# A change to a kernel

A Trainium2 kernel in raw Bass. Each change is traced through the code before it is run; then its result is given, and at the end why.

## The inputs

From the reference program:

~~~python
D_MODEL = 2048
BATCH = 1
SEQ = 256
DEPTH = 2
CHUNK = 64
Q_BLOCK = 128
ROPE_THETA = 500000.0
NORM_EPS = 1e-6
NEG_INF = -1e30
PLE_DIM = 256
HEAD_DIM = 128
A_HEADS = 6
A_Q_RANK = 384
A_KV_RANK = 256
A_NOPE = 128
A_ROPE = 64
A_V = 128
A_WIDTH = A_HEADS * A_V
B_HEADS = 5
B_WIDTH = B_HEADS * HEAD_DIM
IDX_HEADS = 8
IDX_DIM = 64
TOPK_MAX = 256
C_HEADS = 5
C_QK = 64
C_V = 128
C_WIDTH = C_HEADS * C_V
D_MIX = A_WIDTH + B_WIDTH + C_WIDTH
IN_SPLITS = (A_Q_RANK, A_KV_RANK, A_ROPE, A_WIDTH,
             B_WIDTH, B_WIDTH, B_WIDTH, IDX_HEADS * IDX_DIM, IDX_DIM, IDX_HEADS, B_WIDTH,
             C_HEADS * 2 * C_QK, C_HEADS * 2 * C_QK, C_WIDTH, C_WIDTH)
D_IN = sum(IN_SPLITS)
DEPTH_2 = 1
CTX_LEN = 256
GRID_W = 64
CHUNK_2 = 128
EPS = 1e-6
ADA_CHUNKS = 6
R_HEADS = 8
R_DK = 64
R_DV = 128
R_QK = R_HEADS * R_DK
R_WIDTH = R_HEADS * R_DV
ROPE_BASE = 10000.0
M_HEADS = 4
M_DK = 128
M_DV = 256
M_QK = M_HEADS * M_DK
M_WIDTH = M_HEADS * M_DV
M_CONV = 3
P_HEADS = 8
def setup_inputs(seed=0):
    out = dict(first_inputs(seed))
    for name, value in second_inputs(seed + 1).items():
        if name != "x":
            out[name + "_2"] = value
    return out
def setup_inputs(seed=0):
    import zlib
    import numpy as np
    out = dict(_drawn_inputs(seed))
    spreads = {}
    factors = {'q_norm_g': 8.0,
     'kv_norm_g': 8.0,
     'lam_k1': 3.21,
     'subln_g': 4.242,
     'norm1_g_2': 3.548,
     'norm2_g_2': 3.113,
     'final_g_2': 2.819}
    for name, (base, spread) in spreads.items():
        noise = np.random.default_rng([zlib.crc32(name.encode()), seed]).standard_normal(out[name].shape)
        drawn = base * np.exp(spread * noise) if base else spread * noise
        out[name] = jnp.asarray(drawn.astype(out[name].dtype))
    for name, factor in factors.items():
        out[name] = (out[name] * factor).astype(out[name].dtype)
    return out
~~~

## The kernel

This version passes the check below. Parts that the changes do not touch are left out, as marked.

~~~python
from contextlib import ExitStack
import numpy as np
import concourse.bass as bass
from concourse import mybir
F32 = mybir.dt.float32
F32R = mybir.dt.float32r
I32 = mybir.dt.int32
U32 = mybir.dt.uint32
ALU = mybir.AluOpType
ACT = mybir.ActivationFunctionType
AX_X = mybir.AxisListType.X
P = 128
# ... lines 13 to 15 left out
KT = D // P
# ... lines 17 to 20 left out
DEPTH = 2
# ... lines 22 to 24 left out
A_Q, A_KV, A_ROPE, A_HEADS, HD = 384, 256, 64, 6, 128
B_HEADS, C_HEADS, IDX_HEADS, IDX_DIM, C_QK = 5, 5, 8, 64, 64
# ... lines 27 to 40 left out
WI0 = GC0 + C_HEADS * HD
ZW = WI0 + IDX_HEADS
N_SEL = 64
MIX0 = (GA0, GB0, GC0)
MIXW = (A_HEADS * HD, B_HEADS * HD, C_HEADS * HD)
R_HEADS, R_DK, R_DV = 8, 64, 128
# ... lines 47 to 55 stand in the diff
STREAM += [("kv", 2, 4), ("mvmk", 1, 4), ("mqrq", 1, 4), ("rgmo", 2, 2), ("merge", 6, 0),
           ("out2", 2, 2), ("query", 2, 4), ("experts", GROUPS, 0)]
PAIR0, EVAC0, _pair, _evac = {}, {}, 0, 0
for _n, _p, _e in STREAM:
    PAIR0[_n], EVAC0[_n] = _pair, _evac
# ... lines 61 to 71 stand in the diff
C_N1 = C_KVN + DEPTH * 2
C_N2 = C_N1 + KT
C_CONV = C_N2 + KT
C_SILU = C_CONV + 3 * 8
NCOLS = C_SILU + 2 * KT
B_SUB = 0
B_MGB = B_SUB + DEPTH * HD
B_RDEC = B_MGB + 16
NBC = B_RDEC + 16
def build_program(nc, t):
    ctx = ExitStack()
    with ctx:
        def sb(name, shape, dt=F32):
            return ctx.enter_context(nc.sbuf_tensor(name, shape, dt))
        def sem(name):
            return ctx.enter_context(nc.semaphore(name))
        def two_views(name, shape):
            with nc.sbuf_tensor(name, shape, F32) as plain:
# ... lines 90 to 100 left out
        trig = sb("trig", [P, 2, NT, 32])
# ... lines 102 to 111 left out
        ps = ctx.enter_context(nc.psum_tensor("ps", [P, 8, 512], F32))
# ... lines 113 to 115 left out
        wtail = wsmall[:, 0:256].rearrange("p (l k n) -> p l k n", l=DEPTH, k=KT)
        mod_rows = wsmall[:, 256:768]
        wgates = wsmall[:, 256:512].rearrange("p (k n) -> p k n", k=KT)
# ... lines 119 to 149 left out
        consts_p = sem("consts_p")
        aux = sem("aux")
# ... lines 152 to 176 left out
        def split_act(sc, c, js):
# ... lines 178 to 180 left out
        def split_dve(dve, c, js):
# ... lines 182 to 184 left out
        def stream_split(eng, split, name, n_pairs, evacuate=None, looped=True, ends=False):
            def chunk(i, par):
                c = (i, 2 * PAIR0[name] + par, ADA_BEFORE[name])
                nxt = (i, c[1] + 1, c[2])
                split(eng, c, (3,))
                if not (ends and par == 1 and isinstance(i, int) and i == n_pairs - 1):
                    split(eng, nxt, range(3))
                if evacuate is not None:
                    eng.wait_ge(piece_used[3], place(c, 1, 1))
                    evacuate(i, par)
            if looped:
                with eng.Fori(0, n_pairs - ends) as i:
                    for par in range(2):
                        chunk(i, par)
                if ends:
                    for par in range(2):
                        chunk(n_pairs - 1, par)
            else:
                for i in range(n_pairs):
                    for par in range(2):
                        chunk(i, par)
        def stream_pe(pe, name, n_pairs, evacs, lhs, M=P, tiles=NT):
            base, e0 = PAIR0[name], EVAC0[name]
# ... lines 208 to 220 left out
            if base == 0 and e0 == 0:
                body(0)
                with pe.Fori(1, n_pairs) as i:
                    body(i)
            else:
                with pe.Fori(0, n_pairs) as i:
# ... lines 227 to 234 stand in the diff
                    pe.wait_ge(ada_rows, a)
                pe.wait_ge(piece_full[j], 16 * (ada_place(a) + 1))
                for q in range(PIECE_KT):
                    k = PIECE_KT * j + q
                    mm = pe.matmul(ps[32 * q:32 * q + 2, bank, :], cols[:, C_SILU + 2 * k:C_SILU + 2 * k + 2],
                                   ring[:, j, q * CHUNK:(q + 1) * CHUNK], start=(j == 0), stop=(j == 3), tile_position=(0, 32 * q))
# ... lines 241 to 248 left out
        def ada_act(sc, a, bank):
            sc.wait_ge(piece_used[3], ada_place(a) + 1)
            if a >= 1:
                sc.wait_ge(ada_turned, a)
            for q in range(4):
                c = sc.copy(mod_rows[32 * q:32 * q + 2, :], ps[32 * q:32 * q + 2, bank, :])
            c.then_inc(ada_rows, 1)
        def ada_dve(dve, a, bank):
            dve.wait_ge(ada_turned, a + 1)
            dve.tensor_copy(adac[:, 4 * a:4 * a + 4, :], ps[:, bank, 0:8].rearrange("p (b r) -> p b r", r=2)).then_inc(ada_done, 1)
# ... lines 259 to 286 left out
        def rms_act(act_, k, sources, n, have_sums=False):
            if not have_sums:
                for c, (src, width, junk) in enumerate(sources):
# ... lines 290 to 299 left out
        def rope(dve, x1, x2, heads, half, tmp, out1=None, out2=None):
            cs, sn = (trig[:, f, :, 0:32:32 // half].unsqueeze(2).to_broadcast([P, NT, heads, half]) for f in range(2))
# ... lines 302 to 306 left out
            dve.tensor_tensor(x1 if out1 is None else out1, a, b, ALU.subtract)
# ... lines 308 to 331 left out
        def keys(s):
# ... lines 333 to 338 left out
        for l in range(DEPTH):
# ... lines 340 to 342 left out
        MIXED0 = {l: l * len(UNITS["C"]) for l in range(DEPTH)}
# ... lines 344 to 355 left out
        def attend_pe(pe, m, l, between=()):
            u0, us = UNIT0[m, l], UNITS[m]
            subs = 2 if m == "C" else 1
            def scores(u):
                hd, s = us[u]
                nk, _ = keys(s)
# ... lines 362 to 378 left out
            def turn(u):
                _, s = us[u]
# ... lines 381 to 409 left out
        def attend_act(act_, m, l):
            u0, us = UNIT0[m, l], UNITS[m]
            def probs(u):
                _, s = us[u]
                nk, _ = keys(s)
# ... lines 415 to 425 left out
            def turned(u):
                _, s = us[u]
# ... lines 428 to 437 left out
        def attend_dve(dve, m, l):
# ... lines 439 to 441 left out
            def logits(u):
                _, s = us[u]
                nk, m0 = keys(s)
# ... lines 445 to 456 left out
            def mix(u):
                _, s = us[u]
                nk, _ = keys(s)
# ... lines 460 to 491 left out
                    sums(u - 1)
        STAGES = [("setup", 0), ("angles", 0)]
        for l in range(DEPTH):
            STAGES += [("norm", l), ("turn_in", l), ("split_in", l), ("project", l), ("prep_a", l), ("turn_a", l), ("heads_a", l),
                       ("values_a", l), ("turn_ar", l), ("attend_a", l), ("prep_b", l), ("turn_b", l), ("turn_idx", l),
                       ("index", l), ("select", l), ("attend_b", l), ("prep_c", l), ("turn_c", l), ("attend_c", l),
# ... lines 498 to 504 stand in the diff
            "soft", "experts_of", "turn_sel", "spread", "experts", "final2")]
        FULL_OF = {"turn_in": 8, "split_in": 2, "turn_a": 3, "heads_a": 8, "values_a": 4, "turn_ar": 2, "turn_b": 5,
                   "turn_idx": 3, "index": 6, "turn_c": 5, "turn_mix": 8, "turn_h": 8, "embed": 8,
                   "head_norm": 4, "experts_of": 4, "turn_x": 8, "turn_ctx": 8, "gates": 4, "gate_rows": 4, "gate_back": 3, "turn_r": 6,
                   "turn_y": 8, "turn_m": 8, "turn_2": 8, "key_scores": 8, "turn_sel": 3}
        full, _f = [], 0
        for name, _ in STAGES:
            full.append(_f)
            _f += FULL_OF.get(name, 0)
        RMS_OF = {"norm": (1, 1), "prep_a": (1, 1), "norm_c": (1, 0), "final1": (1, 1), "norm_x": (1, 1),
                  "head_norm": (1, 0), "norm_2": (1, 1), "final2": (1, 1)}
        rms_k, rms_s, _k, _s = [], [], 0, 0
        for name, _ in STAGES:
            rms_k.append(_k)
            rms_s.append(_s)
            _k += RMS_OF.get(name, (0, 0))[0]
            _s += RMS_OF.get(name, (0, 0))[1]
# ... lines 522 to 538 left out
        def idx_src(s, k):
            return zt[:, s, QI0 + k * P:][:, 0:P] if k < 4 else kid[:, s, :]
        aux_at, _a = {}, 0
        for l in range(DEPTH):
            for what, n in (("a", 2), ("ple", 2)):
                _a += n * 16
# ... lines 545 to 551 stand in the diff
            return lambda k: area[:, k * TOK:(k + 1) * TOK]
        high_in, high_mix, high_2 = tiles_of(r2_r), tiles_of(z_r[:, 8192:12288]), tiles_of(act_r[:, 4096:8192])
        zt_r = z_r[:, :].rearrange("p (t n) -> p t n", t=NT)
        def high_x(k):
            return (act_r[:, 8192 + k * TOK:] if k < 9 else zt_r[:, 1, 6144 + (k - 9) * TOK:] if k < 13
                    else zt_r[:, 1, 4096 + (k - 13) * TOK:])[:, 0:TOK]
# ... lines 558 to 566 left out
        RK, RV, MV, RQ, RG, MO, RAW = 0, 512, 1536, 2560, 3072, 4096, 5120
# ... lines 568 to 571 left out
        dist = zt[:, 0, RAW:RAW + 2048].rearrange("p (d i n) -> p d i n", d=2, i=4)
# ... lines 573 to 575 left out
        b_ada = r2[:, 4096:4096 + 6 * KT]
# ... lines 577 to 610 left out
        SPLITS = {"split_in": [(xT, xT_r, high_in)], "split_mix": [(xT, xT_r, high_mix)], "split_h": [(xT, xT_r, high_mix)],
                  "split_xc": [(xT, xT_r, high_x), (cT, cT_r, high_c)], "split_xy": [(xT, xT_r, high_mix), (yT, yT_r, high_y)],
                  "split_m": [(xT, xT_r, high_2)], "split_2": [(xT, xT_r, high_2)]}
        high0, _h = [], 0
        for name, _ in STAGES:
            high0.append(_h)
            _h += KT * len(SPLITS.get(name, ()))
# ... lines 618 to 632 left out
        def expert_chunk(g, off, up):
            base = 2 * PAIR0["experts"]
            if not up:
                return (g * 2, base + 2 * off - 1, ADA_CHUNKS) if not (isinstance(g, int) and 2 * g + off == 0) else (0, base, ADA_CHUNKS)
            if isinstance(g, int) and 2 * g + off == GROUPS - 1:
                return (0, base + 2 * GROUPS - 1, ADA_CHUNKS)
            return (g * 2, base + 2 * off + 2, ADA_CHUNKS)
# ... lines 640 to 666 left out
        block = ctx.enter_context(nc.Block())
        @block.sync
        def _(sp):
# ... lines 670 to 682 left out
        def _(pool):
            for n, (name, l) in enumerate(STAGES):
                begin(pool, n)
                if name == "setup":
                    pool.dma_start(sti[:, 0:NT], t["positions"]).then_inc(consts_p, 16)
                    pool.dma_start(bc[:, :], t["bc"].partition_broadcast(P)).then_inc(consts_p, 16)
                    pool.dma_start(wsmall[:, 0:256], t["wtail"]).then_inc(consts_p, 16)
                    pool.dma_start(z[:, 0:32], t["inv_freq"].partition_broadcast(P)).then_inc(consts_p, 16)
                    pool.dma_start(z[:, 512:1024], t["lam"].partition_broadcast(P)).then_inc(consts_p, 16)
# ... lines 692 to 697 left out
                elif name == "project" and l == 0:
                    pool.dma_start(w_uq, t["w_uq"][0].rearrange("(k p) n -> p k n", p=P)).then_inc(aux, 16)
                    pool.dma_start(w_ukv, t["w_ukv"][0].rearrange("(k p) n -> p k n", p=P)).then_inc(aux, 16)
                elif name == "attend_a":
                    pool.dma_start(w_ple, t["w_ple"][l].rearrange("(k p) n -> p k n", p=P)).then_inc(aux, 16)
                    pool.dma_start(pT, t["pT"][l].rearrange("(k p) n -> p k n", p=P)).then_inc(aux, 16)
                elif name == "gate" and l + 1 < DEPTH:
                    pool.dma_start(w_uq, t["w_uq"][l + 1].rearrange("(k p) n -> p k n", p=P)).then_inc(aux, 16)
# ... lines 706 to 716 stand in the diff
                    pool.dma_start(dist.rearrange("p d i n -> p (d i n)"), t["dist"]).then_inc(aux, 16)
                elif name == "turn_m":
                    pool.dma_start(keysT.rearrange("p b n -> p (b n)"), t["keysT"]).then_inc(aux, 16)
                elif name == "spread":
                    for b in range(2):
                        pool.wait_ge(sp_stored[b], 8 * (TOK // SB))
# ... lines 723 to 732 left out
                elif name == "final2":
                    pool.dma_start(act[:, 4096:4096 + D], t["final_g2"].partition_broadcast(P)).then_inc(aux, 16)
                end(pool, "pool")
        @block.tensor
        def _(pe):
            def xTk(s, k):
                return xT[:, k, s * P:(s + 1) * P]
            for n, (name, l) in enumerate(STAGES):
# ... lines 741 to 743 left out
                elif name == "split_in":
# ... lines 745 to 753 left out
                elif name == "heads_a":
                    pe.wait_ge(aux, aux_at["a", l])
# ... lines 756 to 772 left out
                elif name == "values_a":
                    for j in range(2):
                        for s in range(NT):
                            for k in range(2):
                                mm = pe.matmul(ps[:, 2 * j + s, 0:384], ckvT[:, k, s * P:(s + 1) * P],
                                               w_ukv[:, k, 768 + j * 384:768 + (j + 1) * 384], start=(k == 0), stop=(k == 1))
                            mm.then_inc(pe_full, 1)
                elif name == "turn_ar":
# ... lines 781 to 788 stand in the diff
                    turn_pe(pe, turn_ab_src("B"), blocks=10)
                elif name == "turn_c":
                    turn_pe(pe, turn_ab_src("C"), blocks=10)
                elif name == "turn_idx":
                    turn_pe(pe, idx_src, blocks=5)
                elif name == "index":
# ... lines 795 to 813 left out
                elif name == "embed":
                    pe.wait_ge(aux, aux_at["ple", l])
# ... lines 816 to 821 left out
                elif name == "gate":
                    stream_pe(pe, f"gate{l}", 2, 2, lambda s, k: pair_of(high_mix, xT_r, s, k))
                elif name == "ada":
                    for a in range(ADA_CHUNKS - ADA_LEFT, ADA_CHUNKS):
                        ada_turn(pe, a - 1, 7)
                        ada_pe(pe, a, 6)
                    ada_turn(pe, ADA_CHUNKS - 1, 7)
                elif name == "turn_x":
                    turn_pe(pe, lambda s, k: ztiles(s)[:, k * P:(k + 1) * P])
                elif name == "turn_ctx":
# ... lines 832 to 834 left out
                elif name == "gates":
                    pe.wait_ge(aux, aux_at["wgates"])
                    for s in range(4):
                        src = (xT if s < 2 else cT)
                        for k in range(KT):
                            mm = pe.matmul(ps[:, s, 0:16], src[:, k, (s % 2) * P:(s % 2 + 1) * P], wgates[:, k, :],
                                           start=(k == 0), stop=(k == KT - 1))
                        mm.then_inc(pe_full, 1)
                elif name == "gate_rows":
                    for dk in range(4):
                        for i, s in enumerate((2, 3, 0, 1)):
# ... lines 846 to 858 left out
                elif name == "kv":
                    stream_pe(pe, "kv", 2, 4, lambda s, k: pair_of(high_x, xT_r, s, k) if s < 2 else pair_of(high_c, cT_r, s - 2, k), tiles=4)
                elif name in ("mvmk", "mqrq", "query"):
                    for i in range(2 if name == "query" else 1):
                        for par in range(2):
                            chunk = 2 * (PAIR0[name] + i) + par
# ... lines 865 to 924 left out
                elif name == "mlstm":
# ... lines 926 to 939 left out
                    def out(v):
# ... lines 941 to 945 left out
                        for s in range(NT):
                            see = [i for i in range(4) if i < 2 or (i - 2 <= s if d == 0 else i - 2 >= s)]
                            for what in range(2):
                                for i in see:
                                    vals = ones[:, 0:1] if what else (czt if i < 2 else zt)[:, i % 2, MV + hd * M_DV:MV + (hd + 1) * M_DV]
                                    dst = ps[:, 6 + s, M_DV:M_DV + 1] if what else ps[:, 6 + s, 0:M_DV]
# ... lines 952 to 961 left out
                elif name == "merge":
                    for n4 in range(4):
                        for which in range(3):
                            c = 3 * n4 + which
                            chunk = 2 * PAIR0["merge"] + c
# ... lines 967 to 1015 left out
                elif name == "experts":
# ... lines 1017 to 1046 left out
                    up(0, 1)
                    with pe.Fori(1, GROUPS // 2 - 1) as g:
                        down(g, 1)
                        up(g, 0)
                        down(g, 2)
                        up(g, 1)
# ... lines 1053 to 1060 stand in the diff
                end(pe, "pe")
        @block.scalar
        def _(sc):
            for n, (name, l) in enumerate(STAGES):
                begin(sc, n)
                f0 = full[n]
                if name == "angles":
                    sc.activation(trig[:, 1, :, :], z[:, 128:192].rearrange("p (t n) -> p t n", t=NT), ACT.Sin)
                    sc.activation(trig[:, 0, :, :], z[:, 192:256].rearrange("p (t n) -> p t n", t=NT), ACT.Sin)
                    sc.activation(st[:, 64:68], st[:, 68:72], ACT.Exp)
                    sc.activation(cols[:, C_SILU:C_SILU + 2 * KT], cols[:, C_SILU:C_SILU + 2 * KT], ACT.Silu)
                    split_act(sc, (0, 0, 0), range(3))
                elif name == "norm":
# ... lines 1074 to 1080 left out
                elif name == "project":
                    stream_split(sc, split_act, f"in{l}", 7, lambda i, par:
                                 sc.copy(zt[:, 0, bass.ds(i * 1024 + par * CHUNK, CHUNK)], ps[:, par * 2, :]).then_inc(evac[par], 1), ends=True)
                elif name == "prep_a":
# ... lines 1085 to 1098 left out
                elif name == "values_a":
# ... lines 1100 to 1105 left out
                elif name in ("attend_a", "attend_b", "attend_c"):
# ... lines 1107 to 1111 left out
                elif name == "index":
# ... lines 1113 to 1122 left out
                elif name == "norm_c":
                    rms_act(sc, rms_k[n], None, NT * C_HEADS, have_sums=True)
                elif name == "turn_mix":
                    turn_evac(sc, "act", f0, lambda k: xT[:, k, :])
                elif name == "turn_h":
                    turn_evac(sc, "act", f0, lambda k: xT[:, k, :])
                elif name == "embed":
                    for c in range(4):
# ... lines 1131 to 1137 stand in the diff
                        if c >= 2:
# ... lines 1139 to 1152 stand in the diff
                    turn_evac(sc, "act", f0, lambda k: xT[:, k, :], scale=lambda k: modc[:, 0, k:k + 1],
                              bias=lambda k: adac[:, k, 0:1])
                elif name == "turn_ctx":
                    turn_evac(sc, "act", f0, lambda k: cT[:, k, :], scale=lambda k: modc[:, 1, k:k + 1],
                              bias=lambda k: adac[:, k, 1:2])
                elif name == "gates_exp":
# ... lines 1159 to 1163 left out
                elif name == "kv":
# ... lines 1165 to 1167 left out
                    stream_split(sc, split_act, "kv", 2, out_kv, looped=False)
                elif name == "mvmk":
# ... lines 1170 to 1177 left out
                    stream_split(sc, split_act, "mvmk", 1, out_m, looped=False)
                elif name == "mqrq":
# ... lines 1180 to 1188 left out
                    stream_split(sc, split_act, "mqrq", 1, out_q, looped=False)
                elif name == "rgmo":
# ... lines 1191 to 1193 left out
                    stream_split(sc, split_act, "rgmo", 2, out_g, looped=False)
# ... lines 1195 to 1201 left out
                elif name == "retention":
                    sc.wait_ge(aux, aux_at["dist"])
                    for u in range(2 * R_HEADS):
# ... lines 1205 to 1207 left out
                        for d in range(2):
                            last = sc.activation(work[:, 2 * (u % 2) + d, :].rearrange("p (i n) -> p i n", i=2), dist[:, d, 2 * half:2 * half + 2, :],
# ... lines 1210 to 1223 left out
                elif name == "merge":
                    for n4 in range(4):
                        for which in range(3):
                            c = 2 * PAIR0["merge"] + 3 * n4 + which
                            split_act(sc, (0, c, ADA_CHUNKS), (3,))
                            split_act(sc, (0, c + 1, ADA_CHUNKS), range(3))
                            if which == 0 and n4 >= 1:
                                sc.wait_ge(mg_sum, n4)
                            if which < 2:
                                sc.wait_ge(piece_used[3], c + ADA_CHUNKS + 1)
# ... lines 1234 to 1243 left out
                elif name == "out2":
                    stream_split(sc, split_act, "out2", 2)
                elif name == "query":
# ... lines 1247 to 1249 left out
                    stream_split(sc, split_act, "query", 2, out_query, looped=False)
# ... lines 1251 to 1272 left out
                elif name == "experts":
                    def next_down(g, off):
                        split_act(sc, expert_chunk(g, off - 1, 1), range(3))
                        gelu(g, off)
                        split_act(sc, expert_chunk(g, off - 1, 1), (3,))
# ... lines 1278 to 1282 left out
                    split_act(sc, expert_chunk(0, 0, 0), (3,))
                    split_act(sc, expert_chunk(0, 1, 0), range(3))
                    gelu(0, 0)
                    split_act(sc, expert_chunk(0, 1, 0), (3,))
                    next_down(0, 1)
                    split_act(sc, expert_chunk(0, 2, 0), range(4))
                    next_down(0, 2)
                    split_act(sc, expert_chunk(1, 1, 0), range(4))
                    with sc.Fori(1, GROUPS // 2 - 1) as g:
                        next_down(g, 1)
                        split_act(sc, expert_chunk(g, 2, 0), range(4))
                        next_down(g, 2)
                        split_act(sc, expert_chunk(g, 3, 0), range(4))
                    next_down(GROUPS // 2 - 1, 1)
                    split_act(sc, expert_chunk(GROUPS // 2 - 1, 1, 1), range(4))
# ... lines 1298 to 1307 stand in the diff
        def _(dve):
            for n, (name, l) in enumerate(STAGES):
                begin(dve, n)
                f0 = full[n]
                if name == "setup":
                    chain(dve, "dve", dve.memset(mask[:, :], 0.0))
# ... lines 1314 to 1316 left out
                    dve.wait_ge(consts_p, 16 * 5)
# ... lines 1318 to 1338 left out
                    lam = z[:, 512:1024].rearrange("p (k l n) -> p k l n", k=4, l=DEPTH)
                    for ly in range(DEPTH):
# ... lines 1341 to 1344 left out
                elif name == "angles":
                    chain(dve, "dve", dve.memset(mod_rows, 0.0))
                    dve.tensor_reduce(sel2[:, :], ident[:, :].rearrange("p (q s) -> p s q", q=4)[:, 0:2, :], AX_X, ALU.add)
                    split_dve(dve, (0, 0, 0), range(3))
                elif name == "norm":
                    if l == 0:
                        e = st[:, 64:68].rearrange("p (l k) -> p l k", k=2)
                        chain(dve, "dve", dve.tensor_tensor(st[:, 60:62], e[:, :, 1], e[:, :, 0], ALU.subtract))
                        for ly in range(DEPTH):
# ... lines 1354 to 1361 left out
                elif name in SPLITS:
                    if name == "split_in":
                        for s in range(NT):
                            dve.wait_ge(pe_full, f0 + s + 1)
                            dve.tensor_copy(zt[:, s, WI0:WI0 + IDX_HEADS], ps[:, 6 + s, 0:IDX_HEADS])
# ... lines 1367 to 1375 left out
                elif name == "project":
                    stream_split(dve, split_dve, f"in{l}", 7, lambda i, par:
                                 dve.tensor_copy(zt[:, 1, bass.ds(i * 1024 + par * CHUNK, CHUNK)], ps[:, par * 2 + 1, :]).then_inc(evac[par], 1), ends=True)
                elif name == "prep_a":
# ... lines 1380 to 1404 left out
                elif name == "values_a":
# ... lines 1406 to 1410 left out
                elif name in ("attend_a", "attend_b", "attend_c"):
                    attend_dve(dve, name[-1].upper(), l)
                elif name == "prep_b":
# ... lines 1414 to 1425 left out
                elif name == "index":
                    dve.wait_ge(rel_done, l * 6 + 6)
                    for hd in range(IDX_HEADS):
                        for s in range(NT):
                            nk, m0 = keys(s)
                            wi = zt[:, s, WI0 + hd:WI0 + hd + 1]
# ... lines 1432 to 1437 left out
                elif name == "select":
                    TAKEN = -3e38
                    chain(dve, "dve", dve.tensor_tensor(kept, score, mask[:, :], ALU.add))
                    for r in range(N_SEL // 8):
                        for s in range(NT):
                            nk, m0 = keys(s)
                            a = dve.max(st[:, 90 + 8 * s:98 + 8 * s], kept[:, m0:m0 + nk])
                        chain(dve, "dve", a)
                        for s in range(NT):
                            nk, m0 = keys(s)
# ... lines 1448 to 1451 left out
                elif name == "prep_c":
# ... lines 1453 to 1455 left out
                elif name == "norm_c":
# ... lines 1457 to 1467 left out
                        chain(dve, "dve", a)
                        dve.tensor_tensor(zt[:, s, GC0:GC0 + 640], r2[:, s * 640:(s + 1) * 640], zt[:, s, GC0:GC0 + 640], ALU.mult)
                elif name in ("turn_mix", "turn_h"):
                    turn_evac(dve, "dve", f0, lambda k: xT[:, k, :])
                elif name == "project_out":
                    def add_out(i, par):
# ... lines 1474 to 1480 stand in the diff
                        dve.tensor_copy(z[:, D + c * CHUNK:][:, 0:CHUNK], ps[:, 2 * c + 1, :])
                elif name == "gate":
                    e0 = EVAC0[f"gate{l}"]
                    def apply(i, par):
                        c = 2 * i + par
                        dve.wait_ge(evac[par], e0 + 2 * i + 2)
                        for s in range(NT):
                            g = r2[:, (par * 2 + s) * 512:][:, 0:512]
                            a = dve.tensor_tensor(g, g, ztiles(s)[:, c * CHUNK:(c + 1) * CHUNK], ALU.mult)
                        chain(dve, "dve", a)
                        for s in range(NT):
                            g = r2[:, (par * 2 + s) * 512:][:, 0:512]
# ... lines 1493 to 1499 stand in the diff
                    for s in range(NT):
                        dve.scalar_tensor_tensor(ht[:, s, :], ht[:, s, :], rs[:, 64 + s:65 + s], act[:, W0:W0 + D], ALU.mult, ALU.mult)
                elif name == "ada":
# ... lines 1503 to 1515 stand in the diff
                        dve.tensor_scalar(r2[:, s * D:(s + 1) * D], r2[:, s * D:(s + 1) * D], rs[:, 66 + s:67 + s], None, ALU.mult)
                elif name == "turn_x":
                    turn_evac(dve, "dve", f0, lambda k: xT[:, k, :], scale=lambda k: modc[:, 0, k:k + 1],
                              bias=lambda k: adac[:, k, 0:1])
                elif name == "turn_ctx":
                    turn_evac(dve, "dve", f0, lambda k: cT[:, k, :], scale=lambda k: modc[:, 1, k:k + 1],
# ... lines 1522 to 1572 left out
                elif name == "kv":
# ... lines 1574 to 1577 left out
                    stream_split(dve, split_dve, "kv", 2, out_kv, looped=False)
                elif name == "mvmk":
# ... lines 1580 to 1587 left out
                    stream_split(dve, split_dve, "mvmk", 1, out_m, looped=False)
                elif name == "mqrq":
# ... lines 1590 to 1596 left out
                    stream_split(dve, split_dve, "mqrq", 1, out_q, looped=False)
                elif name == "rgmo":
# ... lines 1599 to 1601 left out
                    stream_split(dve, split_dve, "rgmo", 2, out_g, looped=False)
                elif name == "conv":
                    def tap(i, ch):
                        return cols[:, C_CONV + i * 8 + ch:C_CONV + i * 8 + ch + 1]
                    def parts(b):
                        return (raw_x[:, b, :], b + 4 if b < 4 else b - 4) if b < 8 else (raw_c[:, b - 8, :], b - 4)
                    for step in range(3):
                        for b in range(12):
                            x, ch = parts(b)
                            o = conv[:, b, :]
                            if step == 0:
                                a = dve.tensor_scalar(o, x, tap(1, ch), None, ALU.mult)
                            elif step == 1:
                                a = dve.scalar_tensor_tensor(o[:, 1:], x[:, 0:TOK - 1], tap(0, ch), o[:, 1:], ALU.mult, ALU.add)
# ... lines 1616 to 1622 stand in the diff
                        rope(dve, heads_of(c0, R_HEADS, R_DK, 0, 32), heads_of(c0, R_HEADS, R_DK, 32, 64), R_HEADS, 32, tmp2)
                elif name == "turn_r":
                    turn_evac(dve, "dve", f0, lambda k: rT[:, k, :], blocks=12)
                elif name == "retention":
                    def ready(u):
                        dve.wait_ge(re_exp, u + 1)
# ... lines 1629 to 1642 left out
                elif name == "mlstm":
# ... lines 1644 to 1653 left out
                    def ready(v):
# ... lines 1655 to 1657 left out
                        chain(dve, "dve", dve.scalar_tensor_tensor(lat, dist[:, d, 2:4, :].rearrange("p i n -> p (i n)"), 1e29, lat,
# ... lines 1659 to 1688 left out
                elif name == "head_norm":
# ... lines 1690 to 1693 left out
                    groups = [(yr, R_HEADS, R_DV, 0)] + [(y, 2, M_DV, 16 + 4 * i) for i, y in enumerate(ym)]
# ... lines 1695 to 1719 left out
                    for s in range(NT):
                        dve.tensor_tensor(zt[:, s, RG:RG + 1024], zt[:, s, RG:RG + 1024], zt[:, s, RV:RV + 1024], ALU.mult)
                        for i, c0 in enumerate((RK, RQ)):
# ... lines 1723 to 1726 left out
                elif name == "merge":
                    for n4 in range(4):
                        for which in range(3):
                            c = 2 * PAIR0["merge"] + 3 * n4 + which
                            split_dve(dve, (0, c, ADA_CHUNKS), (3,))
                            split_dve(dve, (0, c + 1, ADA_CHUNKS), range(3))
                            if which == 2:
                                dve.wait_ge(mg_sig, 2 * n4 + 2)
                                dve.wait_ge(piece_used[3], c + ADA_CHUNKS + 1)
# ... lines 1736 to 1744 left out
                elif name == "out2":
# ... lines 1746 to 1754 left out
                    stream_split(dve, split_dve, "out2", 2, add_gated, looped=False)
# ... lines 1756 to 1762 left out
                elif name == "query":
# ... lines 1764 to 1766 left out
                    stream_split(dve, split_dve, "query", 2, out_query, looped=False)
# ... lines 1768 to 1841 left out
                elif name == "experts":
# ... lines 1843 to 1854 left out
                    def next_down(g, off):
                        split_dve(dve, expert_chunk(g, off - 1, 1), range(3))
                        gates(g, off)
                        split_dve(dve, expert_chunk(g, off - 1, 1), (3,))
                    def this_up(g, off, nxt):
                        c = expert_chunk(g, off, 1)
                        for dc in range(4):
# ... lines 1862 to 1866 left out
                            if nxt is not None and dc >= 1:
                                split_dve(dve, nxt, (dc - 1,))
                        if nxt is not None:
                            split_dve(dve, nxt, (3,))
                    split_dve(dve, expert_chunk(0, 0, 0), (3,))
                    split_dve(dve, expert_chunk(0, 1, 0), range(3))
                    gates(0, 0)
                    split_dve(dve, expert_chunk(0, 1, 0), (3,))
# ... lines 1875 to 1887 left out
                elif name == "final2":
                    dve.wait_ge(aux, aux_at["final2"])
                    for s in range(NT):
                        a = dve.tensor_tensor(yacc[:, s, :], yacc[:, s, :], gt, ALU.mult)
                    chain(dve, "dve", a)
                    for s in range(NT):
                        a = dve.tensor_tensor(ht[:, s, :], ht[:, s, :], yacc[:, s, :], ALU.add)
                    a.then_inc(h_sum, 1)
# ... lines 1896 to 1905 stand in the diff
    n = w.shape[1] // CHUNK
    return w.reshape(4, PIECE_KT, P, n, CHUNK).transpose(3, 0, 2, 1, 4).reshape(n, 4, P, PIECE)
def lay_out(i):
# ... lines 1909 to 1919 stand in the diff
    wg, gr, gm = w2[:, 6144:6160], w2[:, 6160:6160 + D], w2[:, 6160 + D:6160 + 2 * D]
    for w in (rk, rv, mv, mk, mq, rq, rg, mo):
        parts.append(pack_chunks(w))
    outs = np.concatenate([i["w_ret_out_2"][0], i["w_mlstm_out_2"][0]])
    merge = np.stack([pack_chunks(w) for w in (gr, gm, outs)], axis=1)
    parts += [merge.reshape(-1, 4, P, PIECE), pack_chunks(i["w_out_2"][0]), pack_chunks(i["peer_query_2"][0])]
# ... lines 1926 to 1930 left out
    parts += [experts[0:1, 0], np.stack([experts[1:, 0], experts[:-1, 1]], axis=1).reshape(-1, 4, P, PIECE), experts[-1:, 1]]
    stream = np.concatenate(parts)
# ... lines 1933 to 1938 left out
    tail = i["w_in"][:, :, w0:w0 + IDX_HEADS].reshape(DEPTH, KT, P, IDX_HEADS).transpose(2, 0, 1, 3).reshape(P, -1)
# ... lines 1940 to 1948 left out
    trig2 = np.stack([np.cos(ang), np.sin(ang)]).reshape(2, NT, P, 32).transpose(2, 0, 1, 3).astype(f32)
    s, c = tok[:, None], tok[None, :]
    far = 1e30
    dist = np.stack([np.concatenate([TOK + c - s, np.where(c >= s, c - s, far)]),
                     np.concatenate([TOK - c + s, np.where(s >= c, s - c, far)])])
    dist = dist.reshape(2, 4, P, TOK).transpose(2, 0, 1, 3).reshape(P, -1).astype(f32)
    return dict(
# ... lines 1956 to 1959 left out
        w_ple=i["w_ple"], pT=i["p"][:, 0].transpose(0, 2, 1), final_g=i["final_g"], trig2=trig2,
        ctx=i["ctx_2"][0], wgates=wg.reshape(P, KT, 16), dist=dist, b_ada=columns(i["b_ada_2"][0]),
# ... lines 1962 to 1976 left out
~~~

## The check

Each version is built for the chip and then run in the instruction-level simulator with its race detector on. The run must end, and the outputs must be finite and agree with the reference within bounds. A version can fail by a data race, a semaphore race, a deadlock, NaN or inf, wrong values, a read of memory that it has not written, or a refusal by the build. The simulator fills memory that was never written with NaN and refuses most reads of bytes that still belong to an earlier tile.

## Change 1, to the kernel above

~~~diff
--- before.py
+++ after.py
@@ -47,9 +47,17 @@
 M_HEADS, M_DK, M_DV = 4, 128, 256
 P_HEADS, P_KEYS, P_TOPK = 8, 128, 16
 GROUPS = 32
-ADA_STAGES = ("prep_a", "values_a", "attend_a", "prep_b", "index", "select", "attend_b", "prep_c", "norm_c")
+ADA_AT = []
+for _l in range(DEPTH):
+    ADA_AT += [("norm", _l, f"in{_l}")] * (_l > 0)
+    ADA_AT += [(_n, _l, f"out{_l}") for _n in
+               ("prep_a", "values_a", "attend_a", "prep_b", "index", "select", "attend_b", "prep_c", "norm_c")]
+    ADA_AT += [("split_h", _l, f"gate{_l}")]
+ADA_AT += [("final1", 0, "kv"), ("norm_x", 0, "kv")]
 ADA_CHUNKS = 6 * D // CHUNK
-ADA_LEFT = ADA_CHUNKS - DEPTH * len(ADA_STAGES)
+ADA_LEFT = ADA_CHUNKS - len(ADA_AT)
+ADA_NEXT = [n for _, _, n in ADA_AT] + ["kv"] * ADA_LEFT
+ADA_OF = {(n, _l): a for a, (n, _l, _) in enumerate(ADA_AT)}
 STREAM = []
 for _l in range(DEPTH):
     STREAM += [(f"in{_l}", 7, 2), (f"out{_l}", 2, 2), (f"gate{_l}", 2, 2)]
@@ -61,11 +69,9 @@
     _pair += _p
     _evac += _p * _e
 N_CHUNKS = 2 * _pair + ADA_CHUNKS
-ADA_BEFORE = {n: 0 if n == "in0" else len(ADA_STAGES) if n in ("out0", "gate0", "in1") else
-              DEPTH * len(ADA_STAGES) if n in ("out1", "gate1") else ADA_CHUNKS for n, _, _ in STREAM}
+ADA_BEFORE = {n: sum(PAIR0[m] <= PAIR0[n] for m in ADA_NEXT) for n in PAIR0}
 def ada_place(a):
-    n = len(ADA_STAGES)
-    return 2 * PAIR0["out0" if a < n else "out1" if a < 2 * n else "kv"] + a
+    return 2 * PAIR0[ADA_NEXT[a]] + a
 C_NORM = 0
 C_QN = C_NORM + DEPTH * KT
 C_KVN = C_QN + DEPTH * 3
@@ -227,8 +233,6 @@
                     body(i)
         def ada_bank(name):
             return (3, 2) if name.startswith("attend") else (6, 7)
-        def ada_of(name, l):
-            return l * len(ADA_STAGES) + ADA_STAGES.index(name)
         def ada_pe(pe, a, bank, js=range(4)):
             for j in js:
                 if a >= 1 and j == 0:
@@ -498,7 +502,7 @@
                        ("norm_c", l), ("turn_mix", l), ("split_mix", l), ("project_out", l), ("turn_h", l), ("split_h", l),
                        ("embed", l), ("gate", l)]
         STAGES += [(name, 0) for name in (
-            "final1", "load_2", "ada", "mod_cols", "norm_x", "turn_x", "turn_ctx",
+            "final1", "norm_x", "ada", "mod_cols", "turn_x", "turn_ctx",
             "gates", "gates_exp", "gates_log", "gate_rows", "gate_clamp", "gate_back",
             "split_xc", "kv", "mvmk", "mqrq", "rgmo", "join", "conv", "conv_silu", "turn_r", "retention", "mlstm", "head_norm",
             "turn_y", "split_xy", "merge", "turn_m", "split_m", "out2", "norm_2", "turn_2", "split_2", "query", "key_scores", "top_keys",
@@ -545,7 +549,7 @@
                 aux_at[what, l] = _a
         _a += 16
         aux_at["final"] = _a
-        for what in ("trig2", "ctx", "b_ada", "wgates", "dist", "keys", "final2"):
+        for what in ("wgates", "dist", "keys", "final2"):
             _a += 16
             aux_at[what] = _a
         def tiles_of(area):
@@ -706,11 +710,10 @@
                     pool.dma_start(w_ukv, t["w_ukv"][l + 1].rearrange("(k p) n -> p k n", p=P)).then_inc(aux, 16)
                 elif name == "final1":
                     pool.dma_start(act[:, W0:W0 + D], t["final_g"].partition_broadcast(P)).then_inc(aux, 16)
-                elif name == "load_2":
-                    pool.dma_start(trig[:, :, :, :], t["trig2"]).then_inc(aux, 16)
+                    pool.dma_start(trig[:, :, :, :], t["trig2"]).then_inc(consts_p, 16)
                     pool.dma_start(r2[:, 0:4096].rearrange("p (t n) -> p t n", t=NT),
-                                   t["ctx"].rearrange("(t p) d -> p t d", p=P)).then_inc(aux, 16)
-                    pool.dma_start(b_ada, t["b_ada"]).then_inc(aux, 16)
+                                   t["ctx"].rearrange("(t p) d -> p t d", p=P)).then_inc(consts_p, 16)
+                    pool.dma_start(b_ada, t["b_ada"]).then_inc(consts_p, 16)
                 elif name == "mod_cols":
                     pool.dma_start(wgates, t["wgates"]).then_inc(aux, 16)
                 elif name == "conv_silu":
@@ -781,8 +784,8 @@
                     turn_pe(pe, lambda s, k: qr[:, s, k * P:(k + 1) * P], blocks=3)
                 elif name in ("attend_a", "attend_b", "attend_c"):
                     between = []
-                    if name in ADA_STAGES:
-                        a, (b, b2) = ada_of(name, l), ada_bank(name)
+                    if (name, l) in ADA_OF:
+                        a, (b, b2) = ADA_OF[name, l], ada_bank(name)
                         between = [lambda: ada_turn(pe, a - 1, b2)] + [lambda j=j: ada_pe(pe, a, b, (j,)) for j in range(4)]
                     attend_pe(pe, name[-1].upper(), l, between)
                 elif name == "turn_b":
@@ -1053,8 +1056,8 @@
                     down(GROUPS // 2 - 1, 1)
                     up(GROUPS // 2 - 1, 0)
                     up(GROUPS // 2 - 1, 1)
-                if name in ADA_STAGES and not name.startswith("attend"):
-                    a, (b, b2) = ada_of(name, l), ada_bank(name)
+                if (name, l) in ADA_OF and not name.startswith("attend"):
+                    a, (b, b2) = ADA_OF[name, l], ada_bank(name)
                     if a >= 1:
                         ada_turn(pe, a - 1, b2)
                     ada_pe(pe, a, b)
@@ -1131,7 +1134,7 @@
                         sc.wait_ge(pe_full, f0 + 2 * c + 1)
                         sc.copy(z[:, c * CHUNK:(c + 1) * CHUNK], ps[:, 2 * c, :])
                 elif name == "project_out":
-                    stream_split(sc, split_act, f"out{l}", 2)
+                    stream_split(sc, split_act, f"out{l}", 2, ends=True)
                 elif name == "gate":
                     def sigmoids(i, par):
                         c = 2 * i + par
@@ -1139,14 +1142,14 @@
                             sc.wait_ge(gate_used, l * 4 + c - 1)
                         for s in range(NT):
                             sc.activation(r2[:, (par * 2 + s) * 512:][:, 0:512], ps[:, par * 2 + s, :], ACT.Sigmoid).then_inc(evac[par], 1)
-                    stream_split(sc, split_act, f"gate{l}", 2, sigmoids, looped=False, ends=l == DEPTH - 1)
+                    stream_split(sc, split_act, f"gate{l}", 2, sigmoids, looped=False, ends=True)
                 elif name == "final1":
                     rms_act(sc, rms_k[n], [(ht[:, s, :], D, z[:, 2 * D + s * D:][:, 0:D]) for s in range(NT)], NT)
                 elif name == "ada":
                     for a in range(ADA_CHUNKS - ADA_LEFT, ADA_CHUNKS):
                         ada_act(sc, a, 6)
                 elif name == "norm_x":
-                    sc.wait_ge(aux, aux_at["ctx"])
+                    sc.wait_ge(consts_p, 16 * 8)
                     rms_act(sc, rms_k[n], [(ht[:, s, :], D, z[:, 2 * D + s * D:][:, 0:D]) for s in range(NT)] +
                             [(r2[:, s * D:(s + 1) * D], D, z[:, 4 * D + s * D:][:, 0:D]) for s in range(NT)], 4)
                 elif name == "turn_x":
@@ -1298,10 +1301,10 @@
                 elif name == "final2":
                     sc.wait_ge(h_sum, 1)
                     rms_act(sc, rms_k[n], [(ht[:, s, :], D, z[:, 2 * D + s * D:][:, 0:D]) for s in range(NT)], NT)
-                if name in ADA_STAGES:
-                    ada_act(sc, ada_of(name, l), ada_bank(name)[0])
-                if name in ("split_mix", "split_xc"):
-                    after = f"out{l}" if name == "split_mix" else "kv"
+                if (name, l) in ADA_OF:
+                    ada_act(sc, ADA_OF[name, l], ada_bank(name)[0])
+                after = {"split_mix": f"out{l}", "embed": f"gate{l}", "split_in": f"in{l}" * l, "split_xc": "kv"}.get(name)
+                if after:
                     split_act(sc, (0, 2 * PAIR0[after], ADA_BEFORE[after]), range(3))
                 end(sc, "act")
         @block.vector
@@ -1474,7 +1477,7 @@
                         for s in range(NT):
                             hc = ht[:, s, bass.ds(i * 1024 + par * CHUNK, CHUNK)]
                             dve.tensor_tensor(hc, ps[:, par * 2 + s, :], hc, ALU.add).then_inc(evac[par], 1)
-                    stream_split(dve, split_dve, f"out{l}", 2, add_out)
+                    stream_split(dve, split_dve, f"out{l}", 2, add_out, ends=True)
                 elif name == "embed":
                     for c in range(4):
                         dve.wait_ge(pe_full, f0 + 2 * c + 2)
@@ -1493,7 +1496,7 @@
                             hc = ht[:, s, c * CHUNK:(c + 1) * CHUNK]
                             a = dve.tensor_tensor(hc, hc, g, ALU.add)
                         a.then_inc(gate_used, 1)
-                    stream_split(dve, split_dve, f"gate{l}", 2, apply, looped=False, ends=l == DEPTH - 1)
+                    stream_split(dve, split_dve, f"gate{l}", 2, apply, looped=False, ends=True)
                 elif name == "final1":
                     rms_dve(dve, rms_k[n], NT, sums=rms_s[n])
                     dve.wait_ge(aux, aux_at["final"])
@@ -1503,13 +1506,13 @@
                     for a in range(ADA_CHUNKS - ADA_LEFT - 1, ADA_CHUNKS):
                         ada_dve(dve, a, 7)
                 elif name == "mod_cols":
-                    dve.wait_ge(aux, aux_at["b_ada"])
+                    dve.wait_ge(consts_p, 16 * 8)
                     chain(dve, "dve", dve.tensor_tensor(adac[:, :, :], adac[:, :, :], b_ada.unsqueeze(2).to_broadcast([P, 6 * KT, 2]), ALU.add))
                     for m, (g0, sec, r) in enumerate(((C_N1, SC1, 0), (C_N1, SC1, 1), (C_N2, SC2, 0))):
                         chain(dve, "dve", dve.tensor_scalar(modc[:, m, :], adac[:, sec:sec + KT, r], 1.0, None, ALU.add))
                         dve.tensor_tensor(modc[:, m, :], modc[:, m, :], cols[:, g0:g0 + KT], ALU.mult)
                 elif name == "norm_x":
-                    dve.wait_ge(aux, aux_at["ctx"])
+                    dve.wait_ge(consts_p, 16 * 8)
                     rms_dve(dve, rms_k[n], 4, sums=rms_s[n])
                     for s in range(NT):
                         dve.tensor_scalar(ztiles(s), ht[:, s, :], rs[:, 64 + s:65 + s], None, ALU.mult)
@@ -1616,7 +1619,7 @@
                             else:
                                 a = dve.scalar_tensor_tensor(o[:, 0:TOK - 1], x[:, 1:], tap(2, ch), o[:, 0:TOK - 1], ALU.mult, ALU.add)
                         chain(dve, "dve", a)
-                    dve.wait_ge(aux, aux_at["trig2"])
+                    dve.wait_ge(consts_p, 16 * 8)
                     def tmp2(i, w):
                         return act[:, 8192 + i * 512:][:, 0:w]
                     for c0 in (RQ, RK):
@@ -1896,10 +1899,10 @@
                     rms_dve(dve, rms_k[n], NT, sums=rms_s[n])
                     for s in range(NT):
                         dve.scalar_tensor_tensor(ht[:, s, :], ht[:, s, :], rs[:, 64 + s:65 + s], act[:, 4096:4096 + D], ALU.mult, ALU.mult)
-                if name in ADA_STAGES and ada_of(name, l) >= 1:
-                    ada_dve(dve, ada_of(name, l) - 1, ada_bank(name)[1])
-                if name in ("split_mix", "split_xc"):
-                    after = f"out{l}" if name == "split_mix" else "kv"
+                if ADA_OF.get((name, l), 0) >= 1:
+                    ada_dve(dve, ADA_OF[name, l] - 1, ada_bank(name)[1])
+                after = {"split_mix": f"out{l}", "embed": f"gate{l}", "split_in": f"in{l}" * l, "split_xc": "kv"}.get(name)
+                if after:
                     split_dve(dve, (0, 2 * PAIR0[after], ADA_BEFORE[after]), range(3))
                 end(dve, "dve")
 def pack_chunks(w):
@@ -1909,11 +1912,13 @@
     f32 = np.float32
     w0 = KI0 + IDX_DIM
     order = np.concatenate([np.arange(w0), np.arange(w0 + IDX_HEADS, ZW), np.arange(w0, w0 + IDX_HEADS)])
-    parts = []
-    ada, n = pack_chunks(i["w_ada_2"][0]), len(ADA_STAGES)
+    parts, ada = [], pack_chunks(i["w_ada_2"][0])
+    def ada_before(name):
+        return [ada[a:a + 1] for a in range(ADA_CHUNKS) if ADA_NEXT[a] == name]
     for l in range(DEPTH):
-        parts += [pack_chunks(i["w_in"][l][:, order[:WI0]]), ada[l * n:(l + 1) * n], pack_chunks(i["w_o"][l]), pack_chunks(i["w_pg"][l])]
-    parts.append(ada[DEPTH * n:])
+        for name, w in ((f"in{l}", i["w_in"][l][:, order[:WI0]]), (f"out{l}", i["w_o"][l]), (f"gate{l}", i["w_pg"][l])):
+            parts += ada_before(name) + [pack_chunks(w)]
+    parts += ada_before("kv")
     w2 = i["w_in_2"][0]
     rq, rk, rv, rg = w2[:, 0:512], w2[:, 512:1024], w2[:, 1024:2048], w2[:, 2048:3072]
     mq, mk, mv, mo = w2[:, 3072:3584], w2[:, 3584:4096], w2[:, 4096:5120], w2[:, 5120:6144]
~~~

### Trace

1. Hunks in order.
   - ADA tables: the 24 modulation chunks get a (stage, layer, next stream) list; `ADA_LEFT`, `ADA_NEXT` and `ADA_OF` follow.
   - `ADA_BEFORE` and `ada_place` are rebuilt, which moves stream positions and hence the `piece_full` and `piece_used` thresholds.
   - `ada_of` is removed.
   - STAGES drops `load_2` and puts `norm_x` before `ada`.
   - `aux_at` loses `trig2`, `ctx` and `b_ada`.
   - The three DMAs (`trig`, `r2[:, 0:4096]`, `b_ada`) move to `final1` on `consts_p`.
   - PE takes ADA work by `ADA_OF` (banks 3/2 and 6/7).
   - ACT and DVE: `ends=True` for out and gate, waits `consts_p >= 128`, ADA tails by `ADA_OF`, and a new `after` table for pre-splits.
   - `lay_out` packs the stream in the new order.

2. Counts of the ADA table. Layer 0 gives 9 + 1 = 10. Layer 1 gives 1 + 9 + 1 = 11. Two more (`final1`, `norm_x`) make 23. `ADA_CHUNKS = 6 * 2048 / 512 = 24`, so `ADA_LEFT = 1`. `ADA_NEXT` has 9 out0, 1 gate0, 1 in1, 9 out1, 1 gate1 and 3 kv, which is 24. The order of `ADA_AT` matches STAGES: `split_h` 0 is a=9, `norm` 1 is a=10, `norm_c` 1 is a=19, `split_h` 1 is a=20, `final1` is 21, `norm_x` is 22 and `ada` is 23. Every chunk is computed once, in increasing order.

3. Is a position miscounted? PAIR0: in0 0, out0 7, gate0 9, in1 11, out1 18, gate1 20, kv 22. `ADA_BEFORE`: in0 0, out0 9, gate0 10, in1 11, out1 20, gate1 21, kv and later 24. `ada_place(9) = 18 + 9 = 27`: in0 14 + out0 4 + nine ADA chunks = 27. gate0's first chunk is 18 + 10 = 28, right after. `ada_place(10) = 22 + 10 = 32`; gate0 fills 28..31, and in1 starts at 22 + 11 = 33. `ada_place(20) = 40 + 20 = 60`, with out1 at 36 + 20 = 56..59 and gate1 at 61..64. `ada_place(21) = 44 + 21 = 65`, then 66 and 67; kv starts at 44 + 24 = 68. The host emits `ada_before(name)` and then the weight for in, out and gate of each layer, and finally `ada_before("kv")`. That is the same order.

4. Does any split run past an ADA chunk? After out0 comes an ADA chunk, so the prefetch of `nxt` must stop. `stream_split(..., "out", 2, ends=True)` makes `Fori(0, 1)` and then `chunk(1, par)` in Python. Trip i=0 par=0 splits piece 3 of its chunk and 0..2 of the next; par=1 does not satisfy `i == n_pairs - 1`, so it prefetches chunk 2 of the stream, which is still out0. In the tail, i=1 par=0 prefetches the last chunk, and par=1 satisfies `i == n_pairs - 1`, so nothing more. `add_out` with an integer gives `bass.ds(1024 + par * 512, 512)`, which is legal, and the increments stay two per parity and pair. The project stages use the same tail with 7 pairs.

5. Gate with `ends=True` and `looped=False` goes to the `else` branch; the last chunk (i=1, par=1) skips its prefetch for both layers. Both are followed by ADA chunks.

6. Who now splits pieces 0..2 of the first chunk of each stream? out: `split_mix`. gate: the end of `embed`, before stage `gate`. in1: `split_in` with `"in1" * 1`. in0: `"in0" * 0` is empty and falsy, and `angles` has already split it. kv: `split_xc`. Both ACT and DVE carry the same table. The split of in1 needs place 33, and the ring gets there once a=10 has been consumed in `norm`, two stages earlier. Gate's needs 28, after a=9 in `split_h`. No cycle arises. The earlier prefetch held the split data from the end of project_out until gate; the new window lies inside that one, so no new overlap with other buffers appears.

7. ADA handshakes in the new stages. In `norm` 1: PE runs `ada_turn(9, 7)`, which needs ACT's row copy of a=9, made in `split_h` 0; then `ada_pe(10)` into bank 6. ACT waits `piece_used[3] >= 33` and `ada_turned >= 10`, which the ten turns 0..9 give. DVE `ada_dve(9)` waits `ada_turned >= 10` and reads bank 7. In `ada`: PE turns 22, computes 23 and turns 23; ACT copies 23; DVE takes `range(22, 24)`. `norm_x` did DVE chunk 21. All 24 columns are written.

8. Could banks 6 and 7 collide? `norm`, `final1` and `norm_x` show no other PSUM user. `split_h` comes after `turn_h` and before `embed`, which reads banks up to 7; the handoff rests on `begin`/`end`, whose bodies are left out. The Trainium skill says two engines on one bank and quadrant at once collide, so this needs that order. Each ACT and DVE addition stands before `end(sc, "act")` or `end(dve, "dve")`, so it is inside the stage that those calls close. Nothing printed shows a gap.

9. The moved DMAs. `trig` is last read by the ropes of layer 1, before `final1`. `r2` is last used by the sigmoids and `apply` in `gate`; nothing in `final1` reads `r2`. `b_ada` lies at `r2[4096:4192]`. `norm_x` now runs before `mod_cols`, but it writes `r2[:, 0:4096]` with s < 2, so the bias survives. Its junk goes to `z`.

10. Is `consts_p` sound? Setup issues five DMAs, 80, and DVE waits for 80 there. Three more give 128, and every new wait asks for 128. The DMA notes of the Trainium skill warn that a partial sum on a shared semaphore says nothing of which transfer landed; 128 is the whole total, so all three have landed. `aux` now runs `final`, then `wgates` at +16; `wgates` is issued at `mod_cols`, after DVE has waited for `final`. Its destination overlaps `mod_rows`, whose last turn is in `ada`, one stage before.

11. Does the reordering break a reader? `turn_x` now directly follows `mod_cols` and reads `modc`, whose last write is unchained. `turn_h` then `split_h` is the same shape on DVE, writing and then reading `xT` over a stage boundary, so the boundary has to cover a DVE write. `norm_x` reads `ht` of `final1` over another such boundary. The `rms_k` and `rms_s` order of `final1`, `norm_x` is unchanged, and `ada` and `mod_cols` have no `FULL_OF` entry.

12. Weighing: positions, splits, handshakes and DMA totals all agree. The riskiest new access is the overwriting of `r2` by `ctx` in `final1`, right after `gate`; it is closed by `begin(pool, n)` ahead of the issue and by `wait_ge(consts_p, 16 * 8)` for the reader. The hidden body of `begin` is the remaining doubt. The forecast is a pass.

Verdict before the run: it passes the check (chance of passing: 82 in 100).

### Result

The version passed the check.

## Why change 1 passed

A near version failed with a semaphore race:

~~~text
SemaphoreRace: DVE (I-15603) waits for semaphore $146 aux >= 144, which can be met by Pool (I-394) (incremented it to 144) and also by Pool (I-397) (incremented it to 192): on hardware the wait may pass after either.
~~~

From that version to this one:

~~~diff
--- before.py
+++ after.py
@@ -550,5 +550,5 @@
         _a += 16
         aux_at["final"] = _a
-        for what in ("trig2", "ctx", "b_ada", "wgates", "dist", "keys", "final2"):
+        for what in ("wgates", "dist", "keys", "final2"):
             _a += 16
             aux_at[what] = _a
@@ -711,8 +711,8 @@
                 elif name == "final1":
                     pool.dma_start(act[:, W0:W0 + D], t["final_g"].partition_broadcast(P)).then_inc(aux, 16)
-                    pool.dma_start(trig[:, :, :, :], t["trig2"]).then_inc(aux, 16)
+                    pool.dma_start(trig[:, :, :, :], t["trig2"]).then_inc(consts_p, 16)
                     pool.dma_start(r2[:, 0:4096].rearrange("p (t n) -> p t n", t=NT),
-                                   t["ctx"].rearrange("(t p) d -> p t d", p=P)).then_inc(aux, 16)
-                    pool.dma_start(b_ada, t["b_ada"]).then_inc(aux, 16)
+                                   t["ctx"].rearrange("(t p) d -> p t d", p=P)).then_inc(consts_p, 16)
+                    pool.dma_start(b_ada, t["b_ada"]).then_inc(consts_p, 16)
                 elif name == "mod_cols":
                     pool.dma_start(wgates, t["wgates"]).then_inc(aux, 16)
@@ -1150,5 +1150,5 @@
                         ada_act(sc, a, 6)
                 elif name == "norm_x":
-                    sc.wait_ge(aux, aux_at["ctx"])
+                    sc.wait_ge(consts_p, 16 * 8)
                     rms_act(sc, rms_k[n], [(ht[:, s, :], D, z[:, 2 * D + s * D:][:, 0:D]) for s in range(NT)] +
                             [(r2[:, s * D:(s + 1) * D], D, z[:, 4 * D + s * D:][:, 0:D]) for s in range(NT)], 4)
@@ -1507,5 +1507,5 @@
                         ada_dve(dve, a, 7)
                 elif name == "mod_cols":
-                    dve.wait_ge(aux, aux_at["b_ada"])
+                    dve.wait_ge(consts_p, 16 * 8)
                     chain(dve, "dve", dve.tensor_tensor(adac[:, :, :], adac[:, :, :], b_ada.unsqueeze(2).to_broadcast([P, 6 * KT, 2]), ALU.add))
                     for m, (g0, sec, r) in enumerate(((C_N1, SC1, 0), (C_N1, SC1, 1), (C_N2, SC2, 0))):
@@ -1513,5 +1513,5 @@
                         dve.tensor_tensor(modc[:, m, :], modc[:, m, :], cols[:, g0:g0 + KT], ALU.mult)
                 elif name == "norm_x":
-                    dve.wait_ge(aux, aux_at["ctx"])
+                    dve.wait_ge(consts_p, 16 * 8)
                     rms_dve(dve, rms_k[n], 4, sums=rms_s[n])
                     for s in range(NT):
@@ -1620,5 +1620,5 @@
                                 a = dve.scalar_tensor_tensor(o[:, 0:TOK - 1], x[:, 1:], tap(2, ch), o[:, 0:TOK - 1], ALU.mult, ALU.add)
                         chain(dve, "dve", a)
-                    dve.wait_ge(aux, aux_at["trig2"])
+                    dve.wait_ge(consts_p, 16 * 8)
                     def tmp2(i, w):
                         return act[:, 8192 + i * 512:][:, 0:w]
~~~

The delicate place is `final1`, where four loads now start back to back: `final_g`, `trig2`, `ctx` and `b_ada`. DVE waits for the first alone in that same stage, with `dve.wait_ge(aux, aux_at["final"])`.

The counts are 128 after `ple` of layer 1 and 144 for `final`. In the near version all four loads raised `aux`, to 192. The message gives exactly these numbers: `aux >= 144`, with Pool I-394 reaching 144 and I-397 reaching 192. Likely these are the `final_g` and `b_ada` loads and the `final1` wait; the message names no buffers.

The rule behind the message: a wait must not be one that an increment it did not count can help to meet, unless that increment is ordered after the wait or after the increments it counted. The DMA page of the Trainium skill gives the chip's reason: engines finish independently, so increments of a later DMA can fill an earlier one's count while its data is still landing.

Here the three new loads use `.then_inc(consts_p, 16)`. Only `final_g` is then outstanding on `aux` towards 144; `wgates` follows at `mod_cols`. On `consts_p`, setup's five loads give 80, already waited for, and three more give 128. Every new wait asks `16 * 8`, the whole total, so no subset can meet it.

The trace in hindsight. The forecast was right. Step 10 decided it: 80 plus 48 is 128, the full sum, and `aux` carries only `final` until `wgates`.

Step 1 is false in "the 24 modulation chunks get a (stage, layer, next stream) list": `ADA_AT` holds 23 triples, and `ADA_LEFT` is 1. Step 7 is false in "All 24 columns are written": 24 chunks of 4 columns write the 96 columns of `adac`.

Steps 8, 11 and 12 rested on the left-out bodies of `begin` and `end`; step 8 also on left-out lines of `norm`. The simulator run settles those doubts for the simulator only: banks 6 and 7, `modc` before `turn_x`, and `r2` overwritten after `gate`.

To carry over. When DMA loads are moved earlier so that several are in flight on one semaphore, check each wait against all increments outstanding at that moment: it is sound where it asks for their whole total, not for the first load's share while a later load is ordered neither after the wait nor after the first load.
